# A change to a kernel

A Trainium2 kernel in raw Bass. Each change is traced through the code before it is run; then its result is given, and at the end why.

## The inputs

From the reference program:

~~~python
D_MODEL = 1024
BATCH = 1
SEQ = 512
DEPTH = 2
N_A_LAYERS = DEPTH // 2
N_B_LAYERS = DEPTH - N_A_LAYERS
EXPAND = 2
D_A = EXPAND * D_MODEL
POOL_WINDOWS = (2, 4, 8, 16)
N_POOL_GROUPS = len(POOL_WINDOWS)
POOL_GW = D_A // N_POOL_GROUPS
ATTN_PAIRS = ((128, 1), (512, 4), (2048, 16))
N_GROUPS = len(ATTN_PAIRS)
N_HEADS = 16
HEAD_DIM = D_MODEL // N_HEADS
D_B = N_HEADS * HEAD_DIM
BLK = 128
DN_ALPHA = (2 * DEPTH) ** 0.25
DN_BETA = (8 * DEPTH) ** -0.25
LN_EPS = 1e-5
NEG_INF = -1e30
DEPTH_2 = 1
MIX_W = 1024
CONV_K = 3
CONV_GROUPS = 8
HEAD_DIM_2 = 64
N_KV = 4
HPG = N_HEADS // N_KV
KV_W = N_KV * HEAD_DIM_2
L_CMP = 32
STRIDE_CMP = 16
CMP_HIDDEN = 128
L_SEL = 64
N_SEL_BLOCKS = 16
WINDOW = 512
Q_BLOCK = 16
CHUNK = 128
GM_GROUPS = 8
GM_GW = MIX_W // GM_GROUPS
N_BRANCH = 3
EPS = 1e-6
NEG = -1e30
A_OFF = 0
A_COLS = 4 * MIX_W
B_OFF = A_OFF + A_COLS
B_COLS = 2 * MIX_W + 6 * KV_W + 3 * N_HEADS
C_OFF = B_OFF + B_COLS
C_COLS = 3 * MIX_W
G_OFF = C_OFF + C_COLS
def setup_inputs(seed=0):
    out = dict(first_inputs(seed))
    for name, value in second_inputs(seed + 1).items():
        if name != "x":
            out[name + "_2"] = value
    for name, value in third_inputs(seed + 2).items():
        if name != "x":
            out[name + "_3"] = value
    return out
def setup_inputs(seed=0):
    import zlib
    import numpy as np
    out = dict(_drawn_inputs(seed))
    spreads = {}
    factors = {'norm2_w_3': 3.184}
    for name, (base, spread) in spreads.items():
        noise = np.random.default_rng([zlib.crc32(name.encode()), seed]).standard_normal(out[name].shape)
        drawn = base * np.exp(spread * noise) if base else spread * noise
        out[name] = __import__('jax').numpy.asarray(drawn.astype(out[name].dtype))
    for name, factor in factors.items():
        out[name] = (out[name] * factor).astype(out[name].dtype)
    return out
~~~

## The kernel

This version passes the check below. Parts that the changes do not touch are left out, as marked.

~~~python
import math
import numpy as np
import concourse.bass as bass
from concourse import mybir
from contextlib import ExitStack
F32 = mybir.dt.float32
F32R = mybir.dt.float32r
ACT = mybir.ActivationFunctionType
ALU = mybir.AluOpType
AX = mybir.AxisListType
P = 128
S = 512
D = 1024
KT = D // P
# ... lines 15 to 19 left out
RING = 8
# ... lines 21 to 23 left out
FT = 22
# ... lines 25 to 37 left out
KEPT = 16
# ... lines 39 to 87 left out
    order = [("b", 0), ("a", 0), ("b", 1), ("a", 1)]
# ... lines 89 to 97 left out
def build(nc, d, out_t):
    weights = d["weights"]
    n_tiles = weights.shape[0] + 2 * (KEPT + KEPT_FIRST)
    ctx = ExitStack()
    with ctx:
# ... lines 103 to 133 left out
        ring = sb("ring", RING * 1024)
        ring_at = nc.sbuf_base - RING * 1024 * 4
# ... lines 136 to 141 left out
        x_store = nc.dram_tensor("x_store", (KT, P, S), F32).ap()
        half_store = nc.dram_tensor("half_store", (KEPT + KEPT_FIRST, 2, P, 1024), F32).ap()
# ... lines 144 to 157 left out
        w_in = [lasting(f"w_in{s}") for s in range(RING)]
        w_used = lasting("w_used")
# ... lines 160 to 169 left out
        ring_r = [nc.alloc_sbuf_tensor_at(f"ring_r{s}", [P, 1024], F32R, offset=ring_at + s * 4096)
                  for s in range(RING)]
# ... lines 172 to 185 left out
        def load_tiles(sp, t0, n):
            for t in range(t0, min(t0 + n, n_tiles)):
                if t >= RING:
                    sp.wait_ge(w_used, t - RING + 1)
                hd, r = divmod(t - heads_at[0], 8) if heads_at else (-1, 0)
                if 0 <= hd <= KT:
                    sp.dma_start(lo_part(t).bitcast(F32), half_store[4 * hd + r // 2, r % 2]
                                 ).then_inc(w_in[t % RING], 16)
                else:
                    row = t - 8 * KT - 2 * KEPT_TAIL if hd > KT else t
                    sp.dma_start(ring[:, t % RING * 1024:(t % RING + 1) * 1024],
                                 weights[row]).then_inc(w_in[t % RING], 16)
        def hi_part(t):
            return as_r(HB + 2 * (split_no[t] % NHI), 2)
        def lo_part(t):
            return ring_r[t % RING][:, 0:1024]
        def keep_high(act, t, j, hi, hi_in, kept):
            act.wait_ge(w_in[t % RING], 16 * (t // RING + 1))
            if j >= len(hi):
                act.wait_ge(kept, 32 * (j - len(hi) + 1))
            nc.scalar.activation(hi[j % len(hi)], ring[:, t % RING * 1024:(t % RING + 1) * 1024],
                                 ACT.Copy).then_inc(hi_in, 1)
        def keep_low(pool, t, j, hi, hi_in, lo_in):
            pool.wait_ge(hi_in, j + 1)
            nc.gpsimd.tensor_tensor(lo_part(t), ring[:, t % RING * 1024:(t % RING + 1) * 1024],
# ... lines 211 to 216 left out
        def halve_tiles(pool, t0, n):
            for t in range(t0, t0 + n):
                i = split_no[t]
                src = ring[:, t % RING * 1024:(t % RING + 1) * 1024]
                pool.wait_ge(w_in[t % RING], 16 * (t // RING + 1))
# ... lines 222 to 290 left out
        def residual_norm(block, w0, per_out, a_hi, a_lo, a_sem, resid, z, h, h_hi, h_lo, sq0, scale_of,
# ... lines 292 to 312 left out
            def _(sp):
                load_tiles(sp, w0 + RING, n_w)
# ... lines 315 to 483 left out
        def first_block(block):
# ... lines 485 to 531 left out
            def _(sp):
                load_tiles(sp, 0, 1)
                for k in range(KT):
                    sp.dma_start(x_in[:, k], d["x_t"][k * P:(k + 1) * P]).then_inc(x_got[k], 16)
                load_tiles(sp, 1, RING - 1)
                sp.dma_start(con[:], d["con"]).then_inc(con_got, 16)
                sp.dma_start(par[:], d["par"]).then_inc(par_got, 16)
                load_tiles(sp, RING, C0)
# ... lines 540 to 634 left out
            def _(sp):
# ... lines 636 to 639 left out
                load_tiles(sp, C0 + RING, 8)
# ... lines 641 to 723 left out
            def _(sp):
# ... lines 725 to 728 left out
                while j < ROWS:
                    if j >= ROWS_IN_W0 + LATE_SLOTS:
                        load_tiles(sp, V0 + RING + (j - ROWS_IN_W0 - LATE_SLOTS) // 2, 1)
# ... lines 732 to 735 left out
                load_tiles(sp, V0 + RING + n, 24 - n)
# ... lines 737 to 864 left out
            def _(sp):
                t = Q0 + RING
                for j in range(KEPT_FIRST):
                    load_tiles(sp, t, keep_at(j) + 6 - t)
# ... lines 869 to 871 left out
                load_tiles(sp, t, O0 + EARLY + RING - t)
# ... lines 873 to 965 left out
            def _(dve):
# ... lines 967 to 985 left out
                def back(n):
# ... lines 987 to 1006 left out
                for n in range(NU):
                    back(n)
# ... lines 1009 to 1077 left out
        def hybrid_block(block, squared, summed_k, x_in, x_late_in, shifted):
            T0 = w_at[0]
            pre, slots, post = hybrid_jobs()
            keep_at = [5 + 25 * j // 8 for j in range(KEPT)]
# ... lines 1082 to 1094 left out
            END = t
# ... lines 1096 to 1173 left out
            def _(sp):
# ... lines 1175 to 1177 left out
                load_tiles(sp, T0 + RING, 2)
# ... lines 1179 to 1186 left out
                sp.dma_start(x_store.rearrange("k p n -> p k n"), x).then_inc(x_stored, 16)
                load_tiles(sp, T0 + RING + 2, P0 - T0 - 2)
# ... lines 1189 to 1511 left out
            def _(dve):
# ... lines 1513 to 1532 left out
                def back(n):
# ... lines 1534 to 1579 left out
                back(0)
                for n in range(NU):
# ... lines 1582 to 1585 left out
                    if n + 1 < NU:
                        back(n + 1)
# ... lines 1588 to 1621 left out
            gates_got, g2_got, x_back = sem("p_gates_got"), sem("p_g2_got"), sem("p_x_back")
# ... lines 1623 to 1645 left out
            CT0 = END
            N_CT = len(context_order()[0])
            to_split(CT0, N_CT)
# ... lines 1649 to 1651 left out
            def _(pe):
# ... lines 1653 to 1668 left out
                        one(job, yc_hi, yc_lo, yc_lo_in if m == 0 else None)
                    elif kind == "br1":
                        one(job, yn_hi, yn_lo, yn_lo_in if m == 0 else None)
                    elif kind == "gv":
                        q = m % 4
                        pe.wait_ge(w_split, split_no[at[job]] + 1)
                        w_hi, w_lo = parts_of(at[job], S)
                        for kk in range(2):
                            k = 2 * q + kk
                            for j in range(4):
                                b = 4 + j if m < 4 else j
                                if k == 0:
                                    bank_take(pe, b)
                                cols_ = slice(j * P, (j + 1) * P)
                                nc.tensor.matmul(psum[:, b], h_hi[k][:, cols_], w_hi[:, kk], start=(k == 0), stop=False)
                                nc.tensor.matmul(psum[:, b], h_lo[k][:, cols_], w_hi[:, kk], start=False, stop=False)
                                last = nc.tensor.matmul(psum[:, b], h_hi[k][:, cols_], w_lo[:, kk], start=False,
                                                        stop=(k == KT - 1))
                            if kk == 0 and job in keep_before:
                                pe.wait_ge(*kept(job))
                        last.then_inc(w_used, 2 if job in keep_before else 1)
                    elif kind == "gz":
                        if m == 0:
                            pe.wait_ge(ws_ready, 1)
                            pe.wait_ge(gv_ready, 1)
                        spatial(m)
                        one(job, h_hi, h_lo)
                    elif kind == "br2":
                        one(job, yg_hi, yg_lo, yg_lo_in if m == 0 else None)
                    else:
                        one(job, mg_hi, mg_lo, mg_lo_in if m == 0 else None)
                        if m == 0:
                            for b in (6, 7):
                                sum_bank_uses[b] = bk_uses[b]
                                bk_uses[b] += 1
                        if m == 1:
                            pe.wait_ge(vec_added, 1)
                            nc.tensor.matmul(psum[:, 6, 0:CTX], mean_d, stc[:, 1], start=True, stop=True).then_inc(c_sum, 1)
                pe.wait_ge(o_sum, KT - 2)
                nc.tensor.matmul(psum[:, 7], mean_d, sto[:, 1], start=True, stop=False)
                pe.wait_ge(o_sq, KT)
                nc.tensor.matmul(psum[:, 7], mean_d, sqo[:, (KT - 1) % 2], start=False, stop=True).then_inc(o_mean, 1)
                for b in (4, 5, 6):
                    bk_uses[b] += 1
                for hd in range(N_CT // 2):
                    b = context_bank(hd)
                    if hd == N_CT // 2 - 1:
                        bank_take(pe, 6)
                        for k in range(KT):
                            if k < X_ADDED - 1:
                                continue
                            if k == X_ADDED - 1:
                                pe.wait_ge(vec_added, X_ADDED)
                            else:
                                pe.wait_ge(x_sq, k + 1)
                            nc.tensor.matmul(psum[:, 6], mean_d, stx[:, 1] if k < X_ADDED else sqx[KT - 1 - k],
                                             start=(k == X_ADDED - 1), stop=(k == KT - 1)).then_inc(x_sum, 1)
                    bank_take(pe, b)
                    for t in range(2):
                        w = CT0 + 2 * hd + t
                        pe.wait_ge(w_split, split_no[w] + 1)
                        w_hi, w_lo = parts_of(w)
                        for k in range(KT):
                            if hd == 0 and t == 0:
                                pe.wait_ge(c_lo_in, k + 1)
                            last = three(psum[:, b, t * CTX:(t + 1) * CTX], w_hi[:, k], w_lo[:, k], ctx_hi[k],
                                         ctx_lo[k], k == 0, k == KT - 1)
                        last.then_inc(w_used, 1)
            @block.gpsimd
            def _(pool):
                for job in with_kept[NHI:]:
                    if job[0] == "keep":
                        keep_low(pool, at[job], job[1], keep_hi, keep_hi_in, keep_lo_in)
                        continue
                    if job == ("u", 2):
                        pool.wait_ge(tab_got, 48)
                        nc.gpsimd.affine_select(out=ws, in_=ws, pattern=[[0, 8], [1, P]], compare_op=ALU.is_ge,
                                                fill=0.0, base=0, channel_multiplier=-1)
                        pool.drain().then_inc(ws_ready, 1)
                    halve_tiles(pool, at[job], 1)
# ... lines 1749 to 1761 stand in the diff
                act.dma_start(sig1[:, N_G1:], gate_store[KT + EARLY_G2:].rearrange("k p n -> p k n")).then_inc(gates_got, 16)
                for k in range(KT):
                    nc.scalar.activation(yc_hi[k], yc[:, k], ACT.Copy).then_inc(yc_hi_in, 1)
                for k in range(KT):
                    nc.scalar.activation(yn_hi[k], yn[:, k], ACT.Copy).then_inc(yn_hi_in, 1)
                def high_m(m):
                    act.wait_ge(mg_raw, m + 1)
                    nc.scalar.activation(mg_hi[m], mg[:, m], ACT.Copy).then_inc(mg_hi_in, 1)
                def high_g(m):
                    act.wait_ge(yg_raw, m + 1)
                    nc.scalar.activation(yg_hi[m], yg[:, m], ACT.Copy).then_inc(yg_hi_in, 1)
                def take(job):
                    kind, m = job
                    if kind == "br0" and m < EARLY_G1:
                        if m == 0:
                            act.wait_ge(gates_got, 32)
                        nc.scalar.activation(sig1[:, N_G1 + m], sig1[:, N_G1 + m], ACT.Sigmoid)
                        act.drain().then_inc(g1_in, 1)
                    if kind in ("br0", "br1", "br2"):
                        if job == ("br1", 0):
                            act.wait_ge(w_used, at["br0", KT - 1] + 1)
                            act.dma_start(ln_bc, d["ln_bc"]).then_inc(tab_got, 16)
                            act.dma_start(arena[:, 36 * S:38 * S], d["w_s"]).then_inc(tab_got, 16)
                            act.dma_start(bs, d["b_s"]).then_inc(tab_got, 16)
                        if kind == "br2":
                            if m == 0:
                                act.wait_ge(gz_used, KT)
                                act.dma_start(ctx_h, d["ctx_t"].rearrange("(k p) n -> p k n", p=P)
                                              ).then_inc(ctx_got, 16)
                            else:
                                high_m(m - 1)
                            if m == KT - 1:
                                high_m(m)
                                act.wait_ge(ctx_got, 16)
                                act.wait_ge(w_used, at[job] + 1)
                                for k in range(KT):
                                    nc.scalar.activation(sqc[:, k], ctx_h[:, k], ACT.Square).then_inc(c_sq, 1)
                        return
                    if kind == "gv":
                        if m == 3:
                            act.wait_ge(br_done, 2 * KT)
                            act.dma_start(sig2[:, 0:EARLY_G2], gate_store[KT:KT + EARLY_G2].rearrange(
                                "k p n -> p k n")).then_inc(g2_got, 16)
                        if m % 4 == 3:
                            act.wait_ge(w_used, at[job] + 1)
                            for j in range(4):
                                b = 4 + j if m < 4 else j
                                nc.scalar.activation(vt[:, j, m // 4 * S:(m // 4 + 1) * S], psum[:, b],
                                                     ACT.Gelu_apprx_tanh).then_inc(bk_free[b], 1)
                            if m == 7:
                                act.drain().then_inc(gv_in, 1)
                        return
                    b = pbank[job]
                    act.wait_ge(w_used, at[job] + 1)
                    if kind == "g1":
                        nc.scalar.activation(sig1[:, m], psum[:, b], ACT.Sigmoid).then_inc(bk_free[b], 1)
                        act.drain().then_inc(g1_in, 1)
                        if m == 0:
                            act.wait_ge(gates_got, 32)
                        for i in (2 * m, 2 * m + 1):
                            nc.scalar.activation(sig0[:, i], sig0[:, i], ACT.Sigmoid)
                            act.drain().then_inc(g0_in, 1)
                    elif kind == "u":
                        nc.scalar.activation(yg[:, m], psum[:, b], ACT.Gelu_apprx_tanh).then_inc(bk_free[b], 1)
                        act.drain().then_inc(u_in, 1)
                        if m == 1:
                            act.wait_ge(var_in, 1)
                            nc.scalar.activation(stats[:, 56:60], stats[:, 48:56].rearrange(
                                "p (j c) -> p j c", c=2)[:, :, 1], ACT.Sqrt, bias=ccol("eps"))
                            act.drain().then_inc(root_in, 1)
                    elif kind == "gz":
                        if m >= 2:
                            act.wait_ge(gz_used, m - 1)
                        nc.scalar.activation(zg[:, m % 2], psum[:, b], ACT.Silu).then_inc(bk_free[b], 1)
                        act.drain().then_inc(gz_in, 1)
                        if m:
                            high_g(m - 1)
                        if m == KT - 1:
                            act.wait_ge(g2_got, 16)
                            for i in range(EARLY_G2):
# ... lines 1842 to 1893 left out
                for hd in range(N_CT // 2 - 1):
# ... lines 1895 to 1899 left out
                for k in range(KT):
# ... lines 1901 to 1906 left out
                    if k == KT - 2:
                        gate_out_c(N_CT // 2 - 1)
            @block.vector
            def _(dve):
# ... lines 1911 to 1935 left out
                for j in range(4):
                    for g in range(2):
                        nc.vector.bn_stats(stats[:, 12 * j + 6 * g:12 * j + 6 * g + 6], vt[:, j, g * S:(g + 1) * S])
                dve.drain()
                for j in range(4):
                    nc.vector.bn_aggr(stats[:, 48 + 2 * j:50 + 2 * j], stats[:, 12 * j:12 * j + 12])
                dve.drain().then_inc(var_in, 1)
                dve.wait_ge(tab_got, 48)
                for j in range(4):
                    nc.vector.scalar_tensor_tensor(vt[:, j], vt[:, j], stats[:, 48 + 2 * j:49 + 2 * j],
                                                   ln_bc[:, 0:D], ALU.subtract, ALU.mult)
                dve.wait_ge(root_in, 1)
                nc.vector.reciprocal(stats[:, 60:64], stats[:, 56:60])
                dve.drain()
                for j in range(4):
                    nc.vector.scalar_tensor_tensor(vt[:, j], vt[:, j], stats[:, 60 + j:61 + j],
                                                   ln_bc[:, D:2 * D], ALU.mult, ALU.add)
                dve.drain().then_inc(gv_ready, 1)
                def low_g(m):
                    dve.wait_ge(yg_hi_in, m + 1)
                    nc.vector.tensor_tensor(yg_lo[m], yg[:, m], yg_hi[m].bitcast(F32),
                                            ALU.subtract).then_inc(yg_lo_in, 1)
                for g in range(8):
                    dve.wait_ge(sp_done, g + 1)
                    spatial_out = psum[:, 4 + g % 2].rearrange("p (n i) -> p n i", i=P)
                    nc.vector.tensor_tensor(spatial_out, spatial_out,
                                            bs[:, g * P:(g + 1) * P].unsqueeze(1).to_broadcast([P, 4, P]), ALU.add)
                    dve.drain()
                    dve.wait_ge(u_in, g + 1)
                    nc.vector.tensor_tensor(yg[:, g], yg[:, g], psum[:, 4 + g % 2],
                                            ALU.mult).then_inc(bk_free[4 + g % 2], 1)
                    dve.drain()
                    dve.wait_ge(gz_in, g + 1)
                    nc.vector.tensor_tensor(yg[:, g], yg[:, g], zg[:, g % 2], ALU.mult).then_inc(gz_used, 1)
                    dve.drain().then_inc(yg_raw, 1)
                    if g:
                        low_g(g - 1)
                low_g(KT - 1)
                def low_m(m):
                    dve.wait_ge(mg_hi_in, m + 1)
                    nc.vector.tensor_tensor(mg_lo[m], mg[:, m], mg_hi[m].bitcast(F32),
                                            ALU.subtract).then_inc(mg_lo_in, 1)
                for m in range(KT):
                    branch(("br2", m), sig2, g2_in, False)
                    dve.sem_inc(mg_raw, 1)
                    if m:
                        low_m(m - 1)
                low_m(KT - 1)
                c_acc, o_acc = psum[:, 6, 0:CTX], psum[:, 7]
                for b in (6, 7):
                    if sum_bank_uses[b]:
                        dve.wait_ge(bk_free[b], sum_bank_uses[b])
                for k in range(1, KT):
                    dve.wait_ge(c_sq, k + 1)
                    last = nc.vector.tensor_tensor(c_acc if k < KT - 1 else stc[:, 1], c_acc if k > 1 else sqc[:, 0],
                                                   sqc[:, k], ALU.add)
                    if k == KT - 1:
                        last.then_inc(vec_added, 1)
                    else:
                        dve.drain()
                def add_o(m):
                    dve.wait_ge(o_sq, m + 1)
                    nc.vector.tensor_tensor(o_acc if m < KT - 2 else sto[:, 1], o_acc if m > 1 else sqo[:, 0],
                                            sqo[:, m % 2], ALU.add).then_inc(o_sum, 1)
                    if m < KT - 2:
                        dve.drain()
                add_o(1)
                dve.wait_ge(c_root, 1)
                def low_ctx(k):
                    dve.wait_ge(c_hi_in, k + 1)
                    nc.vector.tensor_tensor(ctx_lo[k], ctx_h[:, k], ctx_hi[k].bitcast(F32),
                                            ALU.subtract).then_inc(c_lo_in, 1)
                for k in range(KT):
                    nc.vector.tensor_tensor(ctx_h[:, k], ctx_h[:, k], psum[:, 6, 0:CTX],
                                            ALU.mult).then_inc(c_scaled, 1)
                dve.drain().then_inc(bk_free[6], 1)
                for m in range(2, 6):
                    add_o(m)
                    low_ctx(2 * m - 4)
                    low_ctx(2 * m - 3)
# ... lines 2016 to 2022 stand in the diff
                                                          ALU.mult)
                    if k == KT - 1:
                        last.then_inc(bk_free[7], 1)
                    dve.drain()
                    nc.vector.tensor_tensor(x[:, k], x[:, k], scaled_o, ALU.add).then_inc(x_done, 1)
                    j = k - 1
                    if 1 <= j < X_ADDED:
                        dve.wait_ge(x_sq, j + 1)
                        nc.vector.tensor_tensor(x_acc if j < X_ADDED - 1 else stx[:, 1], x_acc if j > 1 else sqx[0],
                                                sqx[j % 2], ALU.add).then_inc(vec_added, 1)
                        if j == X_ADDED - 1:
                            dve.sem_inc(bk_free[6], 1)
                for b in (4, 5):
                    dve.sem_inc(bk_free[b], 1)
                def low_n(k):
                    dve.wait_ge(n_hi_in, k + 1)
                    nc.vector.tensor_tensor(n_lo[k], hn[:, k], n_hi[k].bitcast(F32), ALU.subtract).then_inc(n_lo_in, 1)
                dve.wait_ge(x_root, 1)
                for k in range(KT):
                    nc.vector.tensor_tensor(hn[:, k], x[:, k], psum[:, 6], ALU.mult).then_inc(x_scaled, 1)
                    if k >= 2:
                        low_n(k - 2)
                low_n(KT - 2)
                low_n(KT - 1)
                dve.sem_inc(bk_free[6], 1)
            w_at[0] = END + N_CT
            return block, n_lo_in, kept_in
        def context_tiles():
            return ([as_r(48 + k // 2, 1)[:, k % 2 * CTX:(k % 2 + 1) * CTX] for k in range(KT)],
                    [as_r(52 + k // 2, 1)[:, k % 2 * CTX:(k % 2 + 1) * CTX] for k in range(KT)],
                    [tiles((44, 45, 46, 47, 56, 57, 58, 59)[hd], 1)[:, 0] for hd in range(KT)])
        def recurrent_heads(block, hn, n_lo_in, kept_in):
            T0 = w_at[0]
            mixed = context_order()[1]
            at_x = {job: T0 + i for i, job in enumerate(mixed)}
            H0 = T0 + len(mixed)
            END = H0 + 8 * KT
            heads_at.append(H0)
            to_split(T0, H0 - T0)
            n_hi, n_lo = singles(16, KT), singles(24, KT)
            ctx_hi, ctx_lo, gates_c = context_tiles()
            vx = tiles(32, KT)
            vc = tiles(60, 4).rearrange("p a (h n) -> p (a h) n", h=2)
            seed = [tiles(40 + 2 * t, 2).rearrange("p a (h n) -> p (a h) n", n=P) for t in range(2)]
            yg = tiles(32, KT)
            ones = arena[:, 77 * S + 256:77 * S + 512]
            NS = 8
            v_in, mask_in, v_summed = sem("gla_v_in"), sem("gla_mask_in"), sem("gla_v_summed")
            b_in, y_hi_in = sem("t_b_in"), sem("t_y_hi")
            y_hi = singles(8, KT)
            sig_b0 = [tiles(t, 1)[:, 0] for t in (44, 48)]
            @block.sync
            def _(sp):
                sp.wait_ge(kept_in, 32 * KEPT)
                load_tiles(sp, T0 + RING, END - T0)
            @block.gpsimd
            def _(pool):
                halve_tiles(pool, T0, H0 - T0)
            @block.vector
            def _(dve):
                nc.vector.memset(ones, 1.0)
            lc = [tiles(64 + b, 1).rearrange("p a (t n) -> p (a t) n", t=2) for b in range(2)]
            kc = [tiles(66 + b, 1).rearrange("p a (t n) -> p (a t) n", t=2) for b in range(2)]
            run_c = [arena[:, 68 * S + b * 520:68 * S + b * 520 + 514].rearrange("p (t n) -> p t n", t=2)
                     for b in range(2)]
            kcd = [tiles(71 + b, 1).rearrange("p a (t n) -> p (a t) n", t=2) for b in range(2)]
            ct_in, ct_clip, ct_log = sem("gla_ct_in"), sem("gla_ct_clip"), sem("gla_ct_log")
            ct_sum, ct_exp, ct_dec = sem("gla_ct_sum"), sem("gla_ct_exp"), sem("gla_ct_dec")
            ct_tr, ct_kt, ct_kv, seeds = sem("gla_ct_tr"), sem("gla_ct_kt"), sem("gla_ct_kv"), sem("gla_ct_seed")
            @block.tensor
            def _(pe):
                def key_turn(hd):
                    pe.wait_ge(ct_dec, hd + 1)
                    bank_take(pe, 6)
                    for t in range(2):
                        for c in range(2):
                            i = 2 * t + c
                            last = nc.tensor.transpose(psum[:, 6, i * P:(i + 1) * P],
                                                       kcd[hd % 2][:, t, c * P:(c + 1) * P], ident)
                    last.then_inc(ct_tr, 1)
# ... lines 2103 to 2136 left out
            def _(act):
# ... lines 2138 to 2177 left out
                act.wait_ge(kept_in, 32 * KEPT)
# ... lines 2179 to 2322 left out
            def _(pe):
                def project_half(hd, part, half):
# ... lines 2325 to 2327 left out
                    if half == 0:
                        for u in range(t, t + n_t):
                            pe.wait_ge(w_in[u % RING], 16 * (u // RING + 1))
# ... lines 2331 to 2336 left out
                def tail_half(i, half):
                    t, b = END + 2 * i, (0, 1, 0, 0)[i]
                    if half == 0:
                        for u in (t, t + 1):
                            pe.wait_ge(w_in[u % RING], 16 * (u // RING + 1))
# ... lines 2342 to 2418 left out
            def _(act):
# ... lines 2420 to 2500 left out
                def tail_sigmoid(i):
                    act.wait_ge(w_used, END + 4 * i + 2)
# ... lines 2503 to 2700 left out
            w_at[0] = END
            return head_done, out_done, b_in, y_hi_in, sig_b0, outputs, mean_square, squares, roots, head_out
        def recurrent_tail(block, mod, a2, head_done, out_done, b_in, y_hi_in, sig_b0, outputs, mean_square, squares,
# ... lines 2704 to 2736 left out
            END = D0 + FT
            to_split(T0 + 2 * KEPT_TAIL, END - T0 - 2 * KEPT_TAIL)
# ... lines 2739 to 2765 left out
            def high_of(act, t):
                if t in A_HI:
                    i = split_no[t]
                    act.wait_ge(w_in[t % RING], 16 * (t // RING + 1))
                    act.wait_ge(w_used, split_tiles[i - NHI] + 1)
                    nc.scalar.activation(hi_part(t), ring[:, t % RING * 1024:(t % RING + 1) * 1024],
# ... lines 2772 to 2774 left out
            def _(sp):
                load_tiles(sp, T0 + RING, END - T0 - RING)
            @block.gpsimd
            def _(pool):
# ... lines 2779 to 2809 left out
                halve_tiles(pool, B0, END - B0)
# ... lines 2811 to 3246 left out
            def _(dve):
# ... lines 3248 to 3251 left out
                def finish(c):
                    if c == 0:
                        dve.wait_ge(o_half, 2)
                    else:
                        dve.wait_ge(w_used, END)
# ... lines 3257 to 3336 left out
            w_at[0] = END
# ... lines 3338 to 3365 left out
def host(inp):
# ... lines 3367 to 3411 left out
    for j in reversed(range(KEPT)):
# ... lines 3413 to 3434 left out
    up = a["w_up_3"][0]
# ... lines 3436 to 3504 left out
~~~

## The check

Each version is built for the chip and then run in the instruction-level simulator with its race detector on. The run must end, and the outputs must be finite and agree with the reference within bounds. A version can fail by a data race, a semaphore race, a deadlock, NaN or inf, wrong values, a read of memory that it has not written, or a refusal by the build. The simulator fills memory that was never written with NaN and refuses most reads of bytes that still belong to an earlier tile.

## Change 1, to the kernel above

~~~diff
--- before.py
+++ after.py
@@ -1749,13 +1749,17 @@
                 halve_tiles(pool, CT0, N_CT)
             @block.sync
             def _(sp):
-                sp.dma_start(x, x_store.rearrange("k p n -> p k n")).then_inc(x_back, 16)
                 t = P0 + RING
                 for j in range(KEPT):
                     load_tiles(sp, t, at["keep", j] + 6 - t)
                     t = at["keep", j] + 6
                     keep_store(sp, at["keep", j], j, keep_hi, keep_lo_in, kept_in, 4 * (j // 2) + 2 + j % 2)
-                load_tiles(sp, t, END + N_CT + RING - t)
+                back = END - 3 * KT
+                load_tiles(sp, t, back - t)
+                for k in range(KT):
+                    load_tiles(sp, back + k, 1)
+                    sp.dma_start(x[:, k], x_store[k]).then_inc(x_back, 16)
+                load_tiles(sp, back + KT, END + N_CT + RING - back - KT)
             @block.scalar
             def _(act):
                 act.dma_start(sig0, gate_store[0:KT].rearrange("k p n -> p k n")).then_inc(gates_got, 16)
@@ -2016,7 +2020,7 @@
                 add_o(KT - 2)
                 x_acc = psum[:, 6]
                 dve.wait_ge(o_root, 1)
-                dve.wait_ge(x_back, 16)
+                dve.wait_ge(x_back, 16 * KT)
                 for k in range(KT):
                     scaled_o = psum[:, 4 + k % 2]
                     last = nc.vector.scalar_tensor_tensor(scaled_o, zo[:, k], g_col[:, k:k + 1], psum[:, 7], ALU.mult,
~~~

### Trace

1. The diff, hunk by hunk.
 - Hunk 1, sync: the single DMA of `x_store` into `x` leaves the head of the stage. The ring loads that followed the keep loop are cut at `back = END - 3 * KT`. Eight slice DMAs into `x[:, k]`, each +16 on `x_back`, alternate with tiles `back`..`back+7`, and the rest follow.
 - Hunk 2, vector: the wait becomes `x_back` >= 128.

2. Can 128 be met early? Eight DMAs add 16 each, 128 in all, and the one printed waiter needs the full total. The Trainium skill's DMA page says partial counts identify no bytes; a full total leaves no such ambiguity. This closes.

3. Are the slices right? `x[:, k]` is [128, 512], and `x_store[k]` of `(KT, P, S)` is [128, 512]. F32 to F32 on the sync queue needs no cast. The write of `x_store` carries `x_stored`; the line that waits on it is left out, and the read only moves later. The printed readers of `x` on vector follow the wait.

4. Can the later reload deadlock? Tile `back+7` is END-17 and waits for `w_used` >= END-17-7 = END-24. Vector waits for `x_back` after `o_root`, when the tensor queue has passed every job below END. No cycle is visible, provided the ring loads are in order.

5. Do the ring loads stay one per tile? The keep loop ends with `t = at["keep", 15] + 6`. The split assumes `t <= back`. If `back - t` is negative, `range(t0, min(t0 + n, n_tiles))` is empty, yet the next loop starts at `back` regardless. So the positions matter.

6. Size of the stage. The printed kinds are br0, br1, br2, u, gv, gz and the output, at KT = 8 each: 56. `g1` handles `sig0` pairs `2 * m, 2 * m + 1`, hence four jobs: 60. The part of g2 that is not early adds g, between 0 and 8. Sixteen keep tiles also take positions, since `w_used` gains 2 for a job in `keep_before`. The total is 76 + g, so END = P0 + 76 + g and `back` = P0 + 52 + g. The construction of `at` is left out, so this is a count from the handlers.

7. Position of the keeps. `keep_at = [5 + 25 * j // 8 ...]` gives 5 for j = 0, 5 + 25 = 30 for j = 8, and 5 + 46 = 51 for j = 15. For j = 0 the loop loads from P0+8 up to P0+11. The host walks `reversed(range(KEPT))`, which fits insertion into the job list by original index; the final index of keep 15 is then 51 + 15 = 66, and t = P0 + 72. If the numbers were already final positions, t = P0 + 57.

8. Comparison. On the first reading 72 exceeds 52 + g for every g up to 8. On the second 57 exceeds it for g below 5. The first is the likelier, so `load_tiles(sp, t, back - t)` probably issues nothing and tiles from P0+52+g to P0+71 are loaded twice.

9. What the second load does, with g = 0 and P0 taken as 0. Tile 52 goes to slot 4; its gate is `w_used` >= 45, long met. Slot 4 was last given tile 68, loaded before the final `keep_store`. Nothing orders that DMA, or the splitting read of tile 68, against the new write. The skill states that DMAs through one queue are not ordered. Two writes overlap in slot 4, and reads in `halve_tiles` overlap them. `w_in[4]` also gains 16 extra, so later waits of `16 * (t // RING + 1)` pass before their tile has landed.

10. The old end of the loads is kept: `back + KT` plus `END + N_CT + RING - back - KT` gives END + N_CT + RING. The gap is only at the lower edge.

11. Forecast. The `x` reload and its count hold up. The lower edge of the split loads appears to lie behind tiles already fetched, so ring slots would be rewritten while in use. Unordered accesses would come first; the surplus `w_in` counts and wrong weights rank after them. The left-out positions leave some chance that `back` is not below `t`, in which case the riskiest access, the late write of `x`, is closed by `dve.wait_ge(x_back, 16 * KT)`.

Verdict before the run: it fails with a data race (chance of passing: 36 in 100).

### Result

The version failed with a data race.

~~~text
RaceCondition: Single-core race (core 0)
WRITE(ring) without proper synchronization with prior op WRITE(ring) that updates w_in1 to 640, but this WRITE only waited on w_in1 >= 624. Both are SDMA packets (numbered per (queue, engine) ring, over the whole run, in the order their producers registered them): prior is packets on HWDGE queue of SP (qSPDynamicHW) engines 0,1,2,3,4,5,6,7,8,9,10,11,12,13,14,15 (#453 on engine 0); current is packets on HWDGE queue of SP (qSPDynamicHW) engines 0,1,2,3,4,5,6,7,8,9,10,11,12,13,14,15 (#457 on engine 0): same ring (engine 0), but no packet from #453 up to (not including) #457 carries DMB or WB, and [cut]
Prior Instruction I-18413 :  SP DMACopy wait:S[w_used]>=306 out=[dt.float32@ring_set+1024:[[8192, 128], [1, 1024]]] in=[dt.float32@in_weights_set+41025536:[[1024, 128], [1, 1024]]] queue=qSPDynamicHW mode=Copy oob_is_err=True cce_op=AluOpType.bypass single_packet=False ant_dge_precooked=True  update:S[w_in1]+=16
Current Instruction I-18420 :  SP DMACopy wait:S[w_used]>=290 out=[dt.float32@ring_set+1024:[[8192, 128], [1, 1024]]] in=[dt.float32@in_weights_set+38928384:[[1024, 128], [1, 1024]]] queue=qSPDynamicHW mode=Copy oob_is_err=True cce_op=AluOpType.bypass single_packet=False ant_dge_precooked=True  update:S[w_in1]+=16
~~~

## Trying a fix

Steps 7 to 9 found this: slot 1's prior write is tile 313 (`w_used` >= 306, `w_in1` to 640); the current one is tile 297 (>= 290), loaded again. The packet gap likely puts `back` at 297 and `t` at 315. The message's end is cut. `back` must start at `t`.

~~~diff
--- before.py
+++ after.py
@@ -1755,6 +1755,5 @@
                     t = at["keep", j] + 6
                     keep_store(sp, at["keep", j], j, keep_hi, keep_lo_in, kept_in, 4 * (j // 2) + 2 + j % 2)
-                back = END - 3 * KT
-                load_tiles(sp, t, back - t)
+                back = t
                 for k in range(KT):
                     load_tiles(sp, back + k, 1)
~~~

Loads now run once per tile from `t` to END + N_CT + RING, so slots and `w_in` counts match the original. With `t` likely 315, the last slice follows a tile that waits for `w_used` >= 315, below END at 321, which the tensor queue reaches without `x`. The total of 128 stays right. The remaining risk is a left-out reader of `x` or waiter on `x_back`, or an access that the early reload ordered. Chance of passing: 88 in 100.

The patched version passed the check.

The run confirms that starting the split loads at `t` removes the fault; the patched version was not run on a chip. It cures the fault: each ring tile is loaded once, and the per-slice reload and the wait for 128 stay. Given up is the fixed start at `END - 3 * KT`. That tile 297 was issued after tile 313 is read from the message; 297 as `back`, 315 as `t` and 321 as END are inferences that rest on left-out lines, and the pass does not prove them.

## Why change 1 failed

The deciding rule comes from the code: one load per tile, in rising order. The gate `w_used` >= `t - RING + 1` frees a slot of the tile eight earlier and says nothing of a later tile already loaded there. Before the change `load_tiles(sp, t, END + N_CT + RING - t)` continued from the keep loop's own `t`, which kept that order.

A chip would be harmed too: nothing holds the second write back until tile 313 has landed and been split, and the Trainium skill's DMA page says one queue does not order its DMAs, so slot 1 can hold tile 297's weights or a mix when tile 313 is read, and surplus increments let later `w_in` waits pass early (not run).

The trace in hindsight. Steps 5 to 8 decided it: `back` below `t`, an empty first call, then a restart behind loaded tiles. Step 9 named the overlapping DMA writes and the old gate.

The "16 extra" of step 9 fits the reload of tile 52 alone and is short of the total: over its own span of tiles 52 to 71, slot 4 repeats tiles 52, 60 and 68, so `w_in[4]` gains 48. The surplus counts it named as a second fault are absent from the patched version, which loads each tile once.

Steps 6 to 8 rested on the left-out construction of `at` and on g; the result settles whether `back` lies below `t`, since tile 313 precedes tile 297 in issue. The exact `back` and g stay unprinted.

To carry over. When a sequence of ring loads is split at a newly computed tile index, compare that index with where the earlier loop stopped: an empty range does not advance the next call, and a tile issued again carries a gate that no longer protects its slot.
